# A change to a kernel

A Trainium2 kernel in raw Bass. Each change is traced through the code before it is run; then its result is given, and at the end why.

## The inputs

From the reference program:

~~~python
D_MODEL = 2048
BATCH = 1
SEQ = 256
DEPTH = 2
N_MIXERS = 2
N_ATTN = (DEPTH + 1) // 2
N_REC = DEPTH // 2
HEAD_DIM = 64
N_Q_HEADS = D_MODEL // HEAD_DIM
N_KV_HEADS = 8
GROUP = N_Q_HEADS // N_KV_HEADS
WINDOW = 128
BLOCK = 128
QKV_DIM = (N_Q_HEADS + 2 * N_KV_HEADS) * HEAD_DIM
LRU_WIDTH = D_MODEL
LRU_BLOCKS = 8
LRU_BLOCK_DIM = LRU_WIDTH // LRU_BLOCKS
LRU_CONV = 4
LRU_C = 8.0
D_FF = 3 * D_MODEL
FFN_CONV = 3
EPS = 1e-6
HEAD_DIM_2 = 128
N_HEADS = D_MODEL // HEAD_DIM_2
MIX_WIDTH = N_HEADS * HEAD_DIM_2
A_HEADS = N_HEADS // 2
A_KV_HEADS = max(1, A_HEADS // 4)
A_GROUP = A_HEADS // A_KV_HEADS
A_Q = A_HEADS * HEAD_DIM_2
A_KV = A_KV_HEADS * HEAD_DIM_2
B_HEADS = N_HEADS - A_HEADS
B_QK_DIM = HEAD_DIM_2 // 2
B_V_DIM = HEAD_DIM_2
B_QK2 = B_HEADS * 2 * B_QK_DIM
B_V = B_HEADS * B_V_DIM
GATE_EVEN = A_Q + B_V
IN_EVEN = A_Q + 2 * A_KV + 2 * B_QK2 + B_V + GATE_EVEN
C_HEADS = N_HEADS
C_WIDTH = C_HEADS * HEAD_DIM_2
IN_ODD = 4 * C_WIDTH
GRID_W = 64
def setup_inputs(seed=0):
    out = dict(first_inputs(seed))
    for name, value in second_inputs(seed + 1).items():
        if name != "x":
            out[name + "_2"] = value
    return out
def setup_inputs(seed=0):
    import zlib
    import numpy as np
    out = dict(_drawn_inputs(seed))
    spreads = {}
    factors = {'mix_norm': 4.038,
     'attn_q_gain': 8.0,
     'attn_k_gain': 8.0,
     'attn_sinks': 4.873,
     'rec_conv_b': 4.331,
     'rec_b_a': 8.0,
     'rec_b_i': 8.0,
     'ffn_conv_b': 4.431,
     'ln_even_g_2': 5.967,
     'a_q_norm_g_2': 8.0,
     'a_k_norm_g_2': 8.0,
     'b_lambda_q1_2': 8.0,
     'b_lambda_k1_2': 8.0,
     'b_lambda_q2_2': 41.533,
     'b_lambda_k2_2': 20.734,
     'b_subln_g_2': 8.0,
     'ln_odd_g_2': 8.0,
     'final_norm_g_2': 7.948}
    for name, (base, spread) in spreads.items():
        noise = np.random.default_rng([zlib.crc32(name.encode()), seed]).standard_normal(out[name].shape)
        drawn = base * np.exp(spread * noise) if base else spread * noise
        out[name] = __import__('jax').numpy.asarray(drawn.astype(out[name].dtype))
    for name, factor in factors.items():
        out[name] = (out[name] * factor).astype(out[name].dtype)
    return out
~~~

## The kernel

This version passes the check below. Parts that the changes do not touch are left out, as marked.

~~~python
import math
from contextlib import ExitStack
import concourse.bass as bass
import numpy as np
from concourse import mybir
from concourse.alu_op_type import AluOpType as ALU
F32, F32R = mybir.dt.float32, mybir.dt.float32r
ACT = mybir.ActivationFunctionType
AX = mybir.AxisListType
P = 128
D_MODEL, SEQ = 2048, 256
KT = D_MODEL // P
# ... lines 13 to 23 left out
RING = 4
LEAD = RING - 1
# ... lines 26 to 32 left out
PHASES = ([("attn", 24), ("wo", 16)]
          + [(f"{kind}0{r}", n) for r in range(ROUNDS) for kind, n in (("up", 32), ("down", 16))]
          + [("lru", 40), ("lru_out", 16)]
# ... lines 36 to 38 left out
BASE, TOTAL = {}, 0
for _name, _n in PHASES:
    BASE[_name], TOTAL = TOTAL, TOTAL + _n
# ... lines 42 to 48 left out
ACTS = {"attn": 0, "up00": 16, "up01": 32, "up02": 48, "lru": 64, "up10": 80, "up11": 96, "up12": 112,
# ... lines 50 to 52 left out
CONVS = {"up00": 0, "up01": 32, "up02": 64, "lru": 96, "up10": 112, "up11": 144, "up12": 176}
GELUS = {"up00": 0, "up01": 16, "up02": 32, "lru": 48, "up10": 64, "up11": 80, "up12": 96}
# ... lines 55 to 57 left out
def lru_xy(i, s, branch):
    place = 2 * s + branch
    return BASE["lru"] + (LRU_UNITS * i - 1 + place + (1 if place else 0) if i else place)
def lru_gates(i):
    return BASE["lru"] + (LRU_UNITS * (i + 1) if i + 1 < LRU_BLOCKS else LRU_UNITS * LRU_BLOCKS - 1)
def x_taken(i, s):
    return BASE["lru"] + (LRU_UNITS * i + 3 * s if i else 1 + 2 * s)
def y_taken(i, s):
    return BASE["lru"] + LRU_UNITS * i + (4 if s else 2)
def inputs_taken(i):
    return BASE["lru"] + LRU_UNITS * (i + 1) + (i + 1 < LRU_BLOCKS)
# ... lines 69 to 72 left out
OUT_GROUPS = [slice(0, 2), slice(2, 6), slice(6, 10), slice(10, 14), slice(14, 16)]
SQ_FIRST, SUMS_FIRST = 8, 4
FINALS = ["wo", "down02", "lru_out", "down12", "even_out", "odd_out"]
# ... lines 76 to 80 left out
    def link(self, ins):
        ins.then_inc(self.s, 1)
        self.k += 1
        self.eng.wait_ge(self.s, self.base + self.k)
def repeat(eng, start, stop, body, chain=None):
    before = chain.k if chain else 0
# ... lines 87 to 97 left out
def build(nc, t):
    ctx = ExitStack()
    with ctx:
# ... lines 101 to 104 left out
        def sem(name):
            return ctx.enter_context(nc.semaphore(name))
        raw = sb("raw", [P, 2, D_MODEL])
        w_head = sb("w_head", [P, RING, D_MODEL], F32R)
        w_tail = sb("w_tail", [P, RING, D_MODEL], F32R)
# ... lines 110 to 113 left out
        kv = sb("kv", [P, 8, SEQ])
        lo = sb("lo", [P, 2, SEQ])
        prod = sb("prod", [P, SEQ])
        sq = sb("sq", [P, SEQ])
        rk = sb("rk", [P, SEQ])
        rstd = sb("rstd", [P, SEQ])
# ... lines 120 to 122 left out
        mask = sb("mask", [P, 2 * SEQ])
# ... lines 124 to 128 left out
        lru = sb("lru", [P, KT, 8])
# ... lines 130 to 145 left out
        unit_bank = [pb("unit0"), pb("unit1")]
        ps_norm, ps_s0, ps_s1, ps_t, ps_o, ps_v = (pb(n) for n in ("norm", "s0", "s1", "tr", "o", "v"))
        wide_bank = [*unit_bank, ps_t, ps_v]
        ps_s = [ps_s0, ps_s1]
        score_bank = [*unit_bank, ps_s0, ps_s1]
        out_bank = {"wo": score_bank, "lru_out": wide_bank, "even_out": score_bank, "odd_out": score_bank}
        cst, cst_even, cst_gain, ones_in = sem("cst"), sem("cst_even"), sem("cst_gain"), sem("ones_in")
        x_in = [sem(f"x_in{c}") for c in range(4)]
        h_head, sq_first, sq_last, eps_set = sem("h_head"), sem("sq_first"), sem("sq_last"), sem("eps_set")
# ... lines 155 to 160 stand in the diff
        gelu_in, gelu_done = sem("gelu_in"), sem("gelu_done")
        norm_in, norm_sq, norm_ss, norm_rk = sem("norm_in"), sem("norm_sq"), sem("norm_ss"), sem("norm_rk")
        q_done, vt_in, vt_mm, vt_done = sem("q_done"), sem("vt_in"), sem("vt_mm"), sem("vt_done")
        rot_in, rot_mm = sem("rot_in"), sem("rot_mm")
        s_mm, s_read, negmax_done, exp_done = sem("s_mm"), sem("s_read"), sem("negmax_done"), sem("exp_done")
        p_done, t_mm, pt_done = sem("p_done"), sem("t_mm"), sem("pt_done")
        o_mm, o_read = sem("o_mm"), sem("o_read")
        qn_sq, qn_ss, qn_root, qn_done = sem("qn_sq"), sem("qn_ss"), sem("qn_root"), sem("qn_done")
        gate_in, gate_th, o_turned, gate_half = sem("gate_in"), sem("gate_th"), sem("o_turned"), sem("gate_half")
        lru_tanh, lru_exp, lru_sq, lru_sum, lru_root, lru_d = (
            sem(n) for n in ("lru_tanh", "lru_exp", "lru_sq", "lru_sum", "lru_root", "lru_d"))
        par_in, par_done, lam_in, lam_done = sem("par_in"), sem("par_done"), sem("lam_in"), sem("lam_done")
        even_free, out_tile, out_sem, out_scaled = (sem(n) for n in ("even_free", "out_tile", "out_sem", "out_scaled"))
        act_chain, dve_chain = sem("act_chain"), sem("dve_chain")
        def col(table, *at):
            last = at[-1]
            return table[(slice(None), *at[:-1], slice(last, last + 1) if known(last) else bass.ds(last, 1))]
        block = ctx.enter_context(nc.Block())
        @block.sync
        def _(sp):
# ... lines 181 to 187 left out
            for dst, name in ((halves, "halves"), (ident, "ident"),
                              (fconv, "fconv"), (lru, "lru"), (dims, "dims"), (slopes, "slopes"),
                              (sinks, "sinks"), (mask, "band")):
                sp.dma_start(dst[:], t[name]).then_inc(cst, 16)
            def load(src, u, slot, width=D_MODEL):
                sp.wait_ge(tail_done, u - 1)
# ... lines 194 to 201 left out
            def stream_lru():
                def load_xy(i, s, branch):
                    u = lru_xy(i, s, branch)
                    load(t[("lru_x", "lru_y")[branch]][2 * i + s], u, u)
# ... lines 206 to 215 left out
            for name, _ in PHASES:
                if name == "up10":
                    sp.wait_ge(even_free, 1)
                    for dst, table in ((store[:, S_COS, :], "cos"), (store[:, S_SIN, :], "sin"),
                                       (store[:, S_PERM, 0:P], "perm"), (store[:, S_D:S_D + 2, :], "dist"),
                                       (mask[:, :], "dilated"), (kv[:, 7, :], "lambdas")):
                        sp.dma_start(dst, t[table]).then_inc(cst_even, 16)
                if name == "lru":
# ... lines 224 to 231 left out
        def _(pe):
            def unit(u, slot, src, middle=(), ready=None, early=(), own=None, norm=None):
                bank, freed = own or (unit_bank[slot % 2], u - 1)
                def by_head(k):
                    pe.matmul(bank[:, :], w_head[:, slot, k * P:(k + 1) * P], src[:, k, :], start=k == 0, stop=False)
                def by_tail(k):
                    return pe.matmul(bank[:, 0:SEQ], w_tail[:, slot, k * P:(k + 1) * P], src[:, k, 0:SEQ],
                                     start=False, stop=k == KT - 1)
                pe.wait_ge(head_done, u + 1)
                if not known(u) or u >= 2:
                    pe.wait_ge(bank_free, freed)
                if ready:
                    pe.wait_ge(tail_done, u + 1)
                    for k in range(KT):
                        if k in (0, KT - 2, KT - 1):
                            pe.wait_ge(ready[0], ready[1] - (2 if k == 0 else KT - 1 - k))
                        by_head(k)
                        last = by_tail(k)
                        if k == KT // 2:
                            for part in middle:
                                part()
                        if k == KT - 4 and norm is not None:
                            token_norm(norm)
                else:
                    for k in range(KT):
                        by_head(k)
                        if k == 3:
                            for part in early:
                                part()
                    for part in middle:
                        part()
                    pe.wait_ge(tail_done, u + 1)
                    for k in range(KT):
                        last = by_tail(k)
                last.then_inc(unit_done, 1)
            def out_unit(name, i, j):
                u = i * RING + (BASE[name] + j)
                unit(u, j, act, own=(out_bank[name][j], u - LEAD))
            def token_norm(n):
                pe.wait_ge(acc_done, KT * n)
                pe.matmul(ps_norm[:, 0:SEQ], ones[:, :], acc[:, :], start=True, stop=True).then_inc(ss_done, 1)
# ... lines 273 to 317 left out
            def plain(name, src, ready=None, norm=None):
                def body(i):
                    for j in range(RING):
                        first = known(i) and j == 0
# ... lines 322 to 337 left out
            def first_unit():
# ... lines 339 to 341 left out
                pe.wait_ge(tail_done, 1)
                for k in range(KT):
                    pe.wait_ge(h_done, k + 1)
                    at = slice(k * P, (k + 1) * P)
                    pe.matmul(unit_bank[0][:, :], w_head[:, 0, at], h[:, k, :], start=k == 0, stop=False)
                    last = pe.matmul(unit_bank[0][:, 0:SEQ], w_tail[:, 0, at], h[:, k, 0:SEQ],
# ... lines 348 to 350 left out
                last.then_inc(unit_done, 1)
# ... lines 352 to 357 left out
            for g in range(1, KV_UNITS):
                unit(BASE["attn"] + g, g % RING, h, (trailing(g - 1),))
            def q_scores(t):
                pe.wait_ge(bank_free, BASE["attn"] + KV_UNITS + t + 1)
# ... lines 362 to 364 left out
                for qt in range(QT):
                    for a in range(2):
                        lanes, keys = slice(HD * a, HD * (a + 1)), (qt + 1) * P
# ... lines 368 to 379 left out
            def q_turn(t, a):
                n, bank = 2 * t + a, (ps_t, ps_v)[a]
# ... lines 382 to 386 left out
                for at, (qt, kt) in enumerate(((0, 0), (1, 0), (1, 1))):
                    last = pe.transpose(bank[:, at * P:(at + 1) * P],
# ... lines 389 to 412 left out
            def q_unit(t):
                g = KV_UNITS + t
                u, slot = BASE["attn"] + g, g % RING
                bank = unit_bank[slot % 2]
                pe.wait_ge(tail_done, u + 1)
                pe.wait_ge(bank_free, u - 1)
                for k in range(KT):
                    at = slice(k * P, (k + 1) * P)
                    pe.matmul(bank[:, 0:SEQ], w_head[:, slot, at], h[:, k, 0:SEQ], start=k == 0, stop=False)
                    pe.matmul(bank[:, 0:SEQ], w_head[:, slot, at], h[:, k, SEQ:2 * SEQ], start=False, stop=False)
                    last = pe.matmul(bank[:, 0:SEQ], w_tail[:, slot, at], h[:, k, 0:SEQ],
# ... lines 424 to 427 left out
                last.then_inc(unit_done, 1)
            for t in range(Q_TILES):
                q_unit(t)
            def wo_step(j, k):
                at = slice(k * P, (k + 1) * P)
                pe.matmul(unit_bank[j][:, :], w_head[:, j, at], act[:, k, :], start=k == 0, stop=False)
                return pe.matmul(unit_bank[j][:, 0:SEQ], w_tail[:, j, at], act[:, k, 0:SEQ],
                                 start=False, stop=k == KT - 1)
            for j in range(2):
                pe.wait_ge(tail_done, BASE["wo"] + j + 1)
                pe.wait_ge(bank_free, BASE["wo"] + j - 1)
                for k in range(KT - 1):
                    pe.wait_ge(act_done, k + 1)
                    wo_step(j, k)
                    q_part(Q_TILES + j, k)
            pe.wait_ge(act_done, KT)
            for j in range(2):
                wo_step(j, KT - 1).then_inc(unit_done, 1)
            for j in range(2, RING):
                out_unit("wo", 0, j)
            with pe.Fori(1, UNITS["wo"] // RING) as i:
                for j in range(RING):
# ... lines 450 to 473 stand in the diff
                pe.wait_ge(tail_done, u + 1)
                pe.wait_ge(act_done, ACTS["lru"] + 2 * i + 2)
                if i:
                    pe.wait_ge(bank_free, inputs_taken(i - 1))
                for kind in range(2):
                    out = ps_s[s][:, kind * SEQ:(kind + 1) * SEQ]
                    for k in range(2):
                        c = s * GATE_W // 2 + (2 * kind + k) * P
                        at = slice(c, c + P)
                        a_head, a_tail = act[:, tile0 + k, 0:SEQ], act[:, tile0 + k, SEQ:2 * SEQ]
                        pe.matmul(out, w_head[:, slot, at], a_head, start=k == 0, stop=False)
                        pe.matmul(out, w_head[:, slot, at], a_tail, start=False, stop=False)
                        last = pe.matmul(out, w_tail[:, slot, at], a_head, start=False, stop=k == 1)
                last.then_inc(unit_done if s else gate_half, 1)
# ... lines 488 to 498 left out
            def out_step(j, k):
                at = slice(k * P, (k + 1) * P)
                pe.matmul(wide_bank[j][:, :], w_head[:, j, at], act[:, k, :], start=k == 0, stop=False)
                return pe.matmul(wide_bank[j][:, 0:SEQ], w_tail[:, j, at], act[:, k, 0:SEQ],
                                 start=False, stop=k == KT - 1)
            last = LRU_BLOCKS - 1
            for j in range(3):
                pe.wait_ge(tail_done, b + j + 1)
                pe.wait_ge(bank_free, (x_taken(last, 0), y_taken(last, 0), x_taken(last, 1))[j])
# ... lines 508 to 510 left out
            for k in range(KT - 2, KT):
                pe.wait_ge(lru_d, k + 1)
                for j in range(3):
                    ins = out_step(j, k)
                    if k == KT - 1:
                        ins.then_inc(unit_done, 1)
            unit(b + 3, 3, act, own=(wide_bank[3], y_taken(last, 1)))
# ... lines 518 to 524 left out
            unit(b, 0, h, ready=(h_done, KT * 5), norm=4)
            unit(b + 1, 1, h)
            unit(b + 2, 2, h, (lambda: head_norm(nk, ones),))
            unit(b + 3, 3, h, (lambda: head_norm(nk + 1, ones, (rot_in, 1)),))
            unit(g, 0, h, (lambda: rotate(0, kv[:, 0, :]),))
            unit(g + 1, 1, h)
            unit(g + 2, 2, h, (lambda: rotate(1, kv[:, 1, :]),))
            unit(g + 3, 3, h)
            unit(g + 4, 0, h, (lambda: turn_v(vk, kv[:, 5, :], QS["even_a"]),))
            unit(g + 5, 1, h, (lambda: turn_v(vk + 1, kv[:, 6, :], QS["even_a"]),))
            unit(g + 6, 2, h)
            unit(g + 7, 3, h)
            def a_rotate(n):
                pe.wait_ge(bank_free, BASE["even_a"] + n + 1)
# ... lines 539 to 560 left out
            for n in range(A_HEADS):
                u = BASE["even_a"] + n
                slot, bank = u % RING, unit_bank[u % 2]
                pe.wait_ge(tail_done, u + 1)
                pe.wait_ge(bank_free, u - 1)
                for k in range(KT):
                    at = slice(k * P, (k + 1) * P)
                    pe.matmul(bank[:, 0:SEQ], w_head[:, slot, at], h[:, k, 0:SEQ], start=k == 0, stop=False)
                    pe.matmul(bank[:, 0:SEQ], w_head[:, slot, at], h[:, k, SEQ:2 * SEQ], start=False, stop=False)
                    last = pe.matmul(bank[:, 0:SEQ], w_tail[:, slot, at], h[:, k, 0:SEQ],
# ... lines 571 to 580 left out
                last.then_inc(unit_done, 1)
            def b_scores(n):
# ... lines 583 to 586 left out
                for qt in range(QT):
                    for half in range(2):
                        lanes = slice(64 * half, 64 * (half + 1))
# ... lines 590 to 633 left out
            for j in range(2):
                pe.wait_ge(tail_done, b + j + 1)
                pe.wait_ge(bank_free, b + j - 1)
# ... lines 637 to 646 left out
            for j in range(2):
                even_out_step(j, KT - 1).then_inc(unit_done, 1)
# ... lines 649 to 662 left out
            def odd_head(i, trail):
                u = i * RING + BASE["odd"]
                unit(u, 0, h, (lambda: odd_turn_p(i - 1),) if trail else (), None if trail else (h_done, KT * 6),
                     norm=None if trail else 5)
# ... lines 667 to 678 left out
            for j in range(2):
                pe.wait_ge(tail_done, b + j + 1)
                pe.wait_ge(bank_free, b + j - 1)
# ... lines 682 to 689 left out
            for j in range(2):
                odd_out_step(j, KT - 1).then_inc(unit_done, 1)
# ... lines 692 to 698 left out
            def last_unit(u, slot):
                bank = unit_bank[slot % 2]
                pe.wait_ge(tail_done, u + 1)
                pe.wait_ge(bank_free, u - 1)
# ... lines 703 to 711 left out
                last.then_inc(unit_done, 1)
# ... lines 713 to 722 left out
        def _(a):
            chain = Chain(a, act_chain)
            def split(u, slot, width=D_MODEL):
                slot, r = slot % RING, slot % 2
                a.wait_ge(loaded[r], u * 8 + (16 - 8 * r))
                if not known(u) or u >= RING:
                    a.wait_ge(unit_done, u - 3)
                a.activation(w_head[:, slot, 0:width], raw[:, r, 0:width], ACT.Copy).then_inc(head_done, 1)
            def lo_half(u, slot, bank=None):
                a.wait_ge(unit_done, u + 1)
                if not known(u) or u >= 2:
                    a.wait_ge(bank_free, u - 1)
                a.activation(lo[:, slot % 2, :], (bank or unit_bank[slot % 2])[:, SEQ:2 * SEQ], ACT.Copy).then_inc(lo_done, 1)
# ... lines 736 to 744 left out
            def token_norm(n):
                a.wait_ge(ss_done, n + 1)
                root(rstd[:, :], ps_norm[:, 0:SEQ], 1.0 / D_MODEL, EPS_COL).then_inc(rstd_done, 1)
# ... lines 748 to 769 left out
            def copy_pt(n):
                a.wait_ge(t_mm, n + 1)
                a.activation(prt[:, :], ps_t[:, :], ACT.Copy).then_inc(pt_done, 1)
            def copy_vt(n, dst):
                a.wait_ge(vt_mm, n + 1)
                a.activation(dst, ps_v[:, 0:SEQ], ACT.Copy).then_inc(vt_done, 1)
# ... lines 776 to 779 left out
            split(0, 0)
            a.wait_ge(cst_gain, 16)
            for c in range(4):
                a.wait_ge(x_in[c], 16)
                for m in range(4 * c, 4 * c + 4):
                    a.activation(h[:, m, 0:SEQ], x[:, m, :], ACT.Copy, scale=gains[:, G_MIX0, m:m + 1])\
                        .then_inc(h_head, 1)
            split(1, 1)
            for m in range(SQ_FIRST, KT):
                a.activation(store[:, m, :], x[:, m, :], ACT.Square).then_inc(sq_last, 1)
            split(2, 2)
            lo_half(BASE["attn"], 0)
            a.wait_ge(eps_set, 1)
            token_norm(0)
            for g in range(KV_UNITS):
                if g:
                    step(BASE["attn"] + g, g % RING)
                else:
                    split(BASE["attn"] + LEAD, LEAD)
                if g < RING:
                    head_square(g, prod[:, :])
# ... lines 801 to 808 left out
            def q_square(t):
                a.wait_ge(bank_free, BASE["attn"] + KV_UNITS + t + 1)
# ... lines 811 to 825 left out
            def q_copy(t, s):
                n, bank = 2 * t + s, (ps_t, ps_v)[s]
# ... lines 828 to 831 left out
                a.activation(to, bank[:, 0:3 * P], ACT.Copy).then_inc(pt_done, 1)
            split(BASE["attn"] + KV_UNITS + LEAD, KV_UNITS + LEAD)
            for t in range(Q_TILES):
# ... lines 835 to 840 left out
                if t + 1 < Q_TILES:
                    g = KV_UNITS + t + 1
                    split(BASE["attn"] + g + LEAD, g + LEAD)
# ... lines 844 to 846 left out
            def residual(name):
# ... lines 848 to 851 left out
                def body(i, last=False):
                    for j in range(RING):
                        u = i * RING + (BASE[name] + j)
                        lo_half(u, j, out_bank[name][j] if name in out_bank else None)
                        if not (last and j == RING - 1):
                            split(u + RING, j)
# ... lines 858 to 876 left out
            def ffn(layer, norm):
                stage_split(f"up{layer}0")
                token_norm(norm)
                for r in range(ROUNDS):
                    up(f"up{layer}{r}", layer, r)
                    residual(f"down{layer}{r}")
            residual("wo")
            ffn(0, 1)
            stage_split("lru")
            token_norm(2)
            def xy_split(i, s, branch):
                split(lru_xy(i, s, branch), lru_xy(i, s, branch))
            def gate_split(i):
# ... lines 890 to 895 stand in the diff
                if i:
                    a.wait_ge(bank_free, inputs_taken(i - 1))
                a.activation(kv[:, 2 + s, :], kv[:, s, :], ACT.Identity,
                             scale=lru[:, m, L_W3:L_W3 + 1], bias=lru[:, m, L_B:L_B + 1]).then_inc(conv_init, 1)
            def lru_gelu(i, s):
                a.wait_ge(bank_free, y_taken(i, s))
                a.activation(store[:, 2 * i + s, :], kv[:, 4 + s, :], ACT.Gelu_apprx_tanh).then_inc(gelu_done, 1)
            def lru_tanhs(i):
                for s in range(2):
                    m = 2 * i + s
                    a.wait_ge(*((unit_done, lru_gates(i) + 1) if s else (gate_half, i + 1)))
# ... lines 907 to 918 left out
                    between()
                for s in range(2):
                    m = 2 * i + s
                    a.activation(lo[:, s, :], pr[:, s, 0:SEQ], ACT.Tanh, scale=spl[:, 1, m:m + 1],
                                 bias=spl[:, 1, m:m + 1])
                a.wait_ge(lru_exp, 2 * i + 2)
                for s in range(2):
                    a.activation(kv[:, 6 + s, :], prt[:, s * SEQ:(s + 1) * SEQ], ACT.Square).then_inc(lru_sq, 1)
            def lru_roots(i):
# ... lines 928 to 963 stand in the diff
            lru_decay(i)
            out_split(2)
            lru_roots(i)
            out_split(3)
            a.wait_ge(lru_d, KT)
            residual("lru_out")
            ffn(1, 3)
            stage_split("even_kv")
            token_norm(4)
# ... lines 973 to 976 left out
            split(b + 2 + LEAD, 2 + LEAD)
# ... lines 978 to 980 left out
            split(b + 3 + LEAD, 3 + LEAD)
            head_root(nk + 1, HD2, used=(rot_in, 1))
            lo_half(b + 3, 3)
            for j in range(UNITS["gates"]):
                split(BASE["gates"] + j + LEAD, j + LEAD)
# ... lines 986 to 994 left out
            def a_square(n):
                a.wait_ge(bank_free, BASE["even_a"] + n + 1)
# ... lines 997 to 1002 left out
            def a_exps(n):
                slot = n % 2
                a.wait_ge(negmax_done, SCORES["even_a"] + n + 1)
                for qt in range(QT):
                    at = slice(qt * SEQ, (qt + 1) * SEQ)
# ... lines 1008 to 1011 left out
            split(b + LEAD, b + LEAD)
            for n in range(A_HEADS):
# ... lines 1014 to 1018 left out
                split(b + n + 1 + LEAD, b + n + 1 + LEAD)
            def b_exps(n):
                for half in range(2):
                    a.wait_ge(negmax_done, SCORES["even_b"] + 2 * n + half + 1)
                    for qt in range(QT):
                        at = pr[:, half, qt * SEQ:(qt + 1) * SEQ]
                        last = a.activation(at, at, ACT.Exp, scale=-1.0, bias=nm[:, half, qt:qt + 1],
                                            accum_out=den[:, half, qt:qt + 1])
                    last.then_inc(exp_done, 1)
# ... lines 1028 to 1032 left out
                chain.link(last)
                chain.link(a.activation(q_root[:, 0:QT], o_ss[:, :], ACT.Ln, scale=1.0 / HD2,
                                        bias=lamb[:, SUBLN_COL:SUBLN_COL + 1]))
                a.activation(q_root[:, 0:QT], q_root[:, 0:QT], ACT.Exp, scale=-0.5).then_inc(qn_root, 1)
            def b_step(i, j):
                step(BASE["even_b"] + RING * i + j, j)
            lo_half(BASE["even_b"], 0)
            split(BASE["even_b"] + 1 + LEAD, 1 + LEAD)
            copy_pt(HEADS["even_a"] + A_HEADS - 1)
            lo_half(BASE["even_b"] + 1, 1)
# ... lines 1043 to 1050 stand in the diff
                a.activation(store[:, S_TH, :], store[:, S_G, :], ACT.Tanh, scale=0.5).then_inc(gate_th, 1)
                copy_pt(HEADS["even_b"] + n)
                a.preload_act_table_set(LN_EXP)
                if i < B_HEADS:
# ... lines 1055 to 1063 stand in the diff
            def odd_head(i, trail):
                u = i * RING + BASE["odd"]
                if trail:
                    split(u + LEAD, LEAD)
                if trail:
                    gate_tanh(i - 1 + GATES["odd"], S_G)
                    copy_pt(i - 1 + HEADS["odd"])
                lo_half(u, 0)
                step(u + 1, 1)
                step(u + 2, 2)
                split(u + (3 + LEAD), 3 + LEAD)
# ... lines 1075 to 1078 left out
            token_norm(5)
            odd_head(0, False)
            repeat(a, 1, C_HEADS, lambda i: odd_head(i, True))
            def closing():
                b, n = BASE["odd_out"], KT * FINALS.index("odd_out")
                def finished(i, j):
                    square(i * RING + (n + j), i * RING + j)
                    a.activation(store[:, i * RING + j, :], x[:, i * RING + j, :], ACT.Copy,
                                 scale=col(gains, G_FINAL, i * RING + j)).then_inc(out_scaled, 1)
                def body(i):
                    for j in range(RING):
                        lo_half(i * RING + (b + j), j, out_bank["odd_out"][j])
                        split(i * RING + (b + j + 1 + LEAD), j + 1 + LEAD)
                        finished(i, j)
                split(b + LEAD, LEAD)
# ... lines 1094 to 1103 left out
            token_norm(6)
        @block.vector
        def _(v):
# ... lines 1107 to 1109 left out
            def tail(u, slot, width=D_MODEL):
                slot %= RING
                v.wait_ge(head_done, u + 1)
                v.tensor_tensor(w_tail[:, slot, 0:width], raw[:, slot % 2, 0:width],
                                w_head[:, slot, 0:width].bitcast(F32), ALU.subtract).then_inc(tail_done, 1)
            def stage_tail(name):
                tail(BASE[name] + LEAD, LEAD)
            def product(u, slot, bank=None):
                v.wait_ge(lo_done, u + 1 - no_lo[0])
                v.tensor_tensor(prod[:, :], (bank or unit_bank[slot % 2])[:, 0:SEQ], lo[:, slot % 2, :], ALU.add)\
                    .then_inc(bank_free, 1)
                v.wait_ge(bank_free, u + 1)
            def scaled(dst, scale=1.0):
                return v.scalar_tensor_tensor(dst, prod[:, :], scale, rstd[:, :], ALU.mult, ALU.mult)
# ... lines 1124 to 1126 left out
            def split_h(m, norm):
                gain = col(gains, norm, m)
                link(v.tensor_scalar(h[:, m, 0:SEQ], x[:, m, :], gain, None, ALU.mult))
                v.scalar_tensor_tensor(h[:, m, SEQ:2 * SEQ], x[:, m, :], gain, h[:, m, 0:SEQ].bitcast(F32),
                                       ALU.mult, ALU.subtract).then_inc(h_done, 1)
            def accumulate(n, first):
                v.wait_ge(sq_done, n + 1)
                if first:
                    v.tensor_copy(acc[:, :], sq[:, :]).then_inc(acc_done, 1)
                else:
                    v.wait_ge(acc_done, n)
                    v.tensor_tensor(acc[:, :], acc[:, :], sq[:, :], ALU.add).then_inc(acc_done, 1)
            def front(n, slot, table, slope, sink=None, extra=False, freed=None):
                v.wait_ge(s_mm, n + 1)
                at = pr[:, slot, :]
                if freed is not None:
                    v.wait_ge(t_mm, freed)
                if table is None:
                    v.tensor_copy(at, ps_s[slot][:, :]).then_inc(s_read, 1)
                else:
                    v.scalar_tensor_tensor(at, table, slope, ps_s[slot][:, :], ALU.mult, ALU.add)\
                        .then_inc(s_read, 1)
                v.wait_ge(s_read, n + 1)
                if extra:
                    link(v.tensor_tensor(at, at, mask[:, :], ALU.add))
# ... lines 1152 to 1157 left out
            def back(n, slot, sink=False):
                v.wait_ge(exp_done, n + 1)
                if sink:
                    link(v.tensor_tensor(den[:, slot, :], den[:, slot, :], sk[:, slot, :], ALU.add))
# ... lines 1162 to 1166 left out
            def back_diff(n):
# ... lines 1168 to 1174 left out
                for qt in range(QT):
                    at, other = (pr[:, s, qt * SEQ:(qt + 1) * SEQ] for s in range(2))
                    last = v.scalar_tensor_tensor(at, other, rd[:, 1, qt:qt + 1], at, ALU.mult, ALU.add)
                last.then_inc(p_done, 1)
            def refine(y, width, eps):
                mean = ps_norm[:, SEQ:2 * SEQ]
                v.tensor_scalar(mean, ps_norm[:, 0:SEQ], 1.0 / width, eps, ALU.mult, ALU.add)
                link(v.scalar_tensor_tensor(acc[:, :], y, -0.5, y, ALU.mult, ALU.mult))
                link(v.tensor_tensor(acc[:, :], acc[:, :], mean, ALU.mult))
                link(v.scalar_tensor_tensor(y, acc[:, :], 1.5, y, ALU.add, ALU.mult))
            def token_norm(n):
                v.wait_ge(rstd_done, n + 1)
                refine(rstd[:, :], D_MODEL, EPS)
# ... lines 1188 to 1191 left out
            for c in range(4):
                v.wait_ge(x_in[c], 16)
                for m in range(4 * c, 4 * c + 4):
                    v.wait_ge(h_head, m + 1)
                    v.scalar_tensor_tensor(h[:, m, SEQ:2 * SEQ], x[:, m, :], gains[:, G_MIX0, m:m + 1],
                                           h[:, m, 0:SEQ].bitcast(F32), ALU.mult, ALU.subtract).then_inc(h_done, 1)
# ... lines 1198 to 1224 left out
            for g in range(KV_UNITS):
# ... lines 1226 to 1231 left out
                if g >= RING:
                    scaled(kv[:, g, :]).then_inc(vt_in, 1)
# ... lines 1234 to 1237 left out
                scaled(prod[:, :]).then_inc(norm_in, 1)
# ... lines 1239 to 1241 left out
                v.scalar_tensor_tensor(kv[:, g, :], prod[:, :], dims[:, C_KG:C_KG + 1], rk[:, :], ALU.mult, ALU.mult)\
                    .then_inc(q_done, 1)
                v.wait_ge(q_done, g + 1)
            def q_taken(t):
                g = KV_UNITS + t
                v.wait_ge(unit_done, BASE["attn"] + g + 1)
                v.scalar_tensor_tensor(store[:, t, :], unit_bank[g % 2][:, 0:SEQ], 1.0, rstd[:, :], ALU.mult, ALU.mult)\
                    .then_inc(bank_free, 1)
            def q_normed(t):
                v.wait_ge(qn_root, t + 1)
                v.tensor_scalar(q_mean[:, :], ps_norm[:, 0:2 * QT], 1.0 / HD, EPS, ALU.mult, ALU.add)
                link(v.scalar_tensor_tensor(q_step[:, :], q_root[:, :], -0.5, q_root[:, :], ALU.mult, ALU.mult))
                link(v.tensor_tensor(q_step[:, :], q_step[:, :], q_mean[:, :], ALU.mult))
                v.scalar_tensor_tensor(rq[:, :], q_step[:, :], 1.5, q_root[:, :], ALU.add, ALU.mult).then_inc(qn_done, 1)
                v.wait_ge(qn_done, t + 1)
            def q_front(t, s):
# ... lines 1258 to 1261 left out
                for qt in range(QT):
                    at = slice(qt * SEQ, qt * SEQ + (qt + 1) * P)
                    v.tensor_tensor_reduce(pr[:, s, at], ps_s[s][:, at], mask[:, at], scale=rq[:, 2 * qt + s:2 * qt + s + 1],
                                           scalar=nsinks[:, n:n + 1], op0=ALU.add, op1=ALU.min,
                                           accum_out=nm[:, s, qt:qt + 1])\
                        .then_inc((s_read, negmax_done)[qt], 1)
            def q_back(t, s):
                n = 2 * t + s
                v.wait_ge(exp_done, n + 1)
                link(v.tensor_tensor(den[:, s, :], den[:, s, :], sk[:, s, :], ALU.add))
# ... lines 1272 to 1281 left out
            for t in range(Q_TILES):
                q_taken(t)
                g = KV_UNITS + t
                tail(BASE["attn"] + g + LEAD, g + LEAD)
# ... lines 1286 to 1294 left out
            def residual(name):
                final = name in FINALS
                norm = FINALS.index(name) + 1 if final else 0
                def body(i, last=False):
                    for j in range(RING):
                        u, m = i * RING + (BASE[name] + j), i * RING + j
                        product(u, j, out_bank[name][j] if name in out_bank else None)
                        add = v.tensor_tensor(x[:, m, :], x[:, m, :], prod[:, :], ALU.add)
                        if final:
                            add.then_inc(x_done, 1)
                            v.wait_ge(x_done, m + (KT * (norm - 1) + 1))
                            split_h(m, norm)
                        else:
                            link(add)
                        if not (last and j == RING - 1):
                            tail(u + RING, j)
                        if final:
                            accumulate(m + KT * (norm - 1), known(m) and m == 0)
# ... lines 1313 to 1316 left out
            def convolve(c, y, taps):
                v.wait_ge(conv_init, c + 1)
                for back_by, w in enumerate(taps, 1):
                    ins = v.scalar_tensor_tensor(y[:, back_by:SEQ], kv[:, 0, 0:SEQ - back_by], w,
                                                 y[:, back_by:SEQ], ALU.mult, ALU.add)
# ... lines 1322 to 1324 left out
            def up(name, layer, r):
                def body(i, final=False):
                    for j in range(RING):
# ... lines 1328 to 1330 left out
                        scaled(kv[:, 0, :]).then_inc(conv_in, 1)
                        if not last and not (r == 0 and known(i) and i == 0 and j == 0):
                            tail(u + LEAD, j + LEAD)
# ... lines 1334 to 1343 left out
                        if last:
                            tail(u + LEAD, j + LEAD)
                repeat(v, 0, 32 // RING - 1, body, chain)
                body(32 // RING - 1, True)
            def ffn(layer, norm):
                stage_tail(f"up{layer}0")
                token_norm(norm)
                for r in range(ROUNDS):
                    up(f"up{layer}{r}", layer, r)
                    residual(f"down{layer}{r}")
            residual("wo")
            ffn(0, 1)
            stage_tail("lru")
            token_norm(2)
            def xy_tail(i, s, branch):
                tail(lru_xy(i, s, branch), lru_xy(i, s, branch))
            def gate_tail(i):
                tail(lru_gates(i), lru_gates(i), GATE_W)
# ... lines 1362 to 1372 stand in the diff
                v.wait_ge(conv_init, CONVS["lru"] + m + 1)
                for back_by, w in enumerate((L_W2, L_W1, L_W0), 1):
                    link(v.scalar_tensor_tensor(xb[:, back_by:SEQ], kv[:, s, 0:SEQ - back_by], lru[:, m, w:w + 1],
                                                xb[:, back_by:SEQ], ALU.mult, ALU.add))
                split_act(m, xb).then_inc(act_done, 1)
            def lru_inputs(i):
                for s in range(2):
                    v.wait_ge(lru_tanh, 2 * i + s + 1)
                    last = v.scalar_tensor_tensor(pr[:, s, SEQ:2 * SEQ], pr[:, s, SEQ:2 * SEQ], 1.0, kv[:, 2 + s, :],
                                                  ALU.add, ALU.mult)
                last.then_inc(bank_free, 1)
            def lru_sums(i):
                for s in range(2):
                    v.wait_ge(lru_sq, 2 * i + s + 1)
                    v.scalar_tensor_tensor(kv[:, 6 + s, :], kv[:, 6 + s, :], 1.0, lo[:, s, :], ALU.add, ALU.mult)\
                        .then_inc(lru_sum, 1)
            def lru_scan(i, s):
                m, decay, into = 2 * i + s, prt[:, s * SEQ:(s + 1) * SEQ], pr[:, s, SEQ:2 * SEQ]
                v.wait_ge(lru_root, m + 1)
                v.wait_ge(bank_free, inputs_taken(i))
                link(v.scalar_tensor_tensor(into, kv[:, 6 + s, :], 0.5, into, ALU.mult, ALU.mult))
                link(v.tensor_tensor_scan(kv[:, 6 + s, :], decay, into, 0.0, ALU.mult, ALU.add))
                v.wait_ge(gelu_done, GELUS["lru"] + m + 1)
                link(v.tensor_tensor(into, kv[:, 6 + s, :], store[:, m, :], ALU.mult))
                v.wait_ge(unit_done, lru_gates(i) + 1)
                split_act(m, into).then_inc(lru_d, 1)
            lru_taken(0, 0, 0)
            lru_conv(0, 0)
            xy_tail(1, 0, 0)
            lru_taken(0, 0, 1)
            lru_taken(0, 1, 0)
            lru_conv(0, 1)
            gate_tail(0)
            for i in range(1, LRU_BLOCKS - 1):
                xy_tail(i, 0, 1)
# ... lines 1408 to 1415 stand in the diff
                lru_sums(i - 1)
                lru_taken(i, 0, 1)
                xy_tail(i + 1, 0, 0)
                lru_taken(i, 1, 0)
                lru_scan(i - 1, 0)
                lru_conv(i, 1)
                gate_tail(i)
            i = LRU_BLOCKS - 1
# ... lines 1424 to 1431 stand in the diff
            lru_sums(i - 1)
            lru_taken(i, 0, 1)
            lru_conv(i, 0)
            lru_taken(i, 1, 0)
            lru_conv(i, 1)
            lru_scan(i - 1, 0)
            out_tail(0)
            lru_taken(i, 1, 1)
            lru_scan(i - 1, 1)
# ... lines 1441 to 1453 left out
            def lambda_sums():
                for n in range(2):
                    part = prod[:, 64 * n:64 * (n + 1)]
                    link(v.tensor_tensor(part, kv[:, 7, 128 * n:128 * n + 64],
                                         kv[:, 7, 128 * n + 64:128 * n + 128], ALU.mult))
                    last = v.tensor_reduce(lamb[:, n:n + 1], part, AX.X, ALU.add)
                last.then_inc(lam_in, 1)
                v.wait_ge(lam_in, 1)
            def query_tables():
                v.wait_ge(lam_done, 1)
                link(v.tensor_tensor(lamb[:, 4:5], lamb[:, 3:4], lamb[:, 2:3], ALU.subtract))
                link(v.tensor_scalar(lamb[:, 5:6], lamb[:, 4:5], -LAMBDA_INIT, None, ALU.add))
# ... lines 1466 to 1472 left out
            def rope(n, at, u):
                v.wait_ge(rot_mm, n + 1)
                v.wait_ge(tail_done, u + LEAD + 1)
                v.tensor_tensor(prod[:, :], ps_v[:, 0:SEQ], store[:, S_SIN, :], ALU.mult)
                link(v.tensor_tensor(at, at, store[:, S_COS, :], ALU.mult))
                v.tensor_tensor(at, at, prod[:, :], ALU.add).then_inc(q_done, 1)
                v.wait_ge(q_done, QS["even_kv"] + n + 1)
            stage_tail("even_kv")
            token_norm(4)
            v.wait_ge(cst_even, 96)
            b, nk = BASE["even_kv"], NORMS["even_kv"]
            for j in range(RING):
# ... lines 1485 to 1489 left out
                if j < 2:
                    scaled(kv[:, j, :]).then_inc(norm_in, 1)
                else:
                    scaled(kv[:, 3 + j, :]).then_inc(vt_in, 1)
                if j:
                    tail(b + j + LEAD, j + LEAD)
            head_scaled(nk + 1, kv[:, 1, :], C_AK)
            v.wait_ge(vt_in, VTS["even_kv"] + 2)
            for j in range(UNITS["gates"]):
                product(BASE["gates"] + j, j)
                scaled(a_gate[j]).then_inc(gate_in, 1)
                tail(BASE["gates"] + j + LEAD, j + LEAD)
                v.wait_ge(gate_th, j + 1)
                link(v.scalar_tensor_tensor(a_gate[j], store[:, S_Q + j % 2, :], 1.0, a_gate[j], ALU.add, ALU.mult))
# ... lines 1504 to 1509 left out
            def token_root(n, width, eps, ss, cols):
                v.wait_ge(qn_root, n + 1)
                v.tensor_scalar(q_mean[:, 0:cols], ss, 1.0 / width, eps, ALU.mult, ALU.add)
                link(v.scalar_tensor_tensor(q_step[:, 0:cols], q_root[:, 0:cols], -0.5, q_root[:, 0:cols], ALU.mult, ALU.mult))
                link(v.tensor_tensor(q_step[:, 0:cols], q_step[:, 0:cols], q_mean[:, 0:cols], ALU.mult))
                v.scalar_tensor_tensor(rq[:, 0:cols], q_step[:, 0:cols], 1.5, q_root[:, 0:cols], ALU.add, ALU.mult)\
                    .then_inc(qn_done, 1)
                v.wait_ge(qn_done, n + 1)
            def a_taken(n):
                u = BASE["even_a"] + n
                v.wait_ge(unit_done, u + 1)
                v.scalar_tensor_tensor(store[:, S_Q + n % 2, :], unit_bank[u % 2][:, 0:SEQ], 1.0, rstd[:, :],
                                       ALU.mult, ALU.mult).then_inc(bank_free, 1)
            def a_rope(n):
# ... lines 1524 to 1526 left out
                v.tensor_tensor(prod[:, :], ps_v[:, 0:SEQ], store[:, S_SIN, :], ALU.mult)
                link(v.tensor_tensor(at, at, store[:, S_COSQ, :], ALU.mult))
                v.tensor_tensor(at, at, prod[:, :], ALU.add).then_inc(q_done, 1)
# ... lines 1530 to 1543 left out
            for n in range(A_HEADS):
                u = BASE["even_a"] + n
                a_taken(n)
                tail(u + LEAD, u + LEAD)
# ... lines 1548 to 1564 left out
            def b_taken(i, j):
# ... lines 1566 to 1569 left out
                elif j == 1:
                    scaled(store[:, S_K, :]).then_inc(q_done, 1)
                else:
                    scaled(store[:, S_V if j == 2 else S_G, :]).then_inc(vt_in if j == 2 else gate_in, 1)
# ... lines 1574 to 1606 left out
            def odd_unit(i, j, skip=False):
                u = i * RING + (BASE["odd"] + j)
                v.wait_ge(tail_done, u + LEAD)
# ... lines 1610 to 1612 left out
                elif j == 1:
                    scaled(store[:, S_K, :]).then_inc(q_done, 1)
                else:
                    scaled(store[:, S_V if j == 2 else S_G, :]).then_inc(vt_in if j == 2 else gate_in, 1)
# ... lines 1617 to 1639 left out
            def closing():
                b, n = BASE["odd_out"], KT * FINALS.index("odd_out")
                def body(i):
                    for j in range(RING):
# ... lines 1644 to 1647 left out
                        v.tensor_tensor(x[:, m, :], x[:, m, :], prod[:, :], ALU.add).then_inc(x_done, 1)
# ... lines 1649 to 1653 left out
                for j in range(RING - 1):
# ... lines 1655 to 1658 left out
                    v.tensor_tensor(x[:, m, :], x[:, m, :], prod[:, :], ALU.add).then_inc(x_done, 1)
                    v.wait_ge(x_done, n + m + 1)
                    accumulate(n + m, False)
                v.wait_ge(unit_done, b + KT)
                v.tensor_tensor(x[:, KT - 1, :], x[:, KT - 1, :], unit_bank[1][:, 0:SEQ], ALU.add).then_inc(x_done, 1)
# ... lines 1664 to 1702 left out
def tables(a):
# ... lines 1704 to 1707 left out
    lru = np.concatenate([a["rec_conv_w"][0], a["rec_conv_b"], a["rec_b_a"].reshape(1, -1),
# ... lines 1709 to 1718 left out
def constants():
# ... lines 1720 to 1732 left out
    for p in range(P):
        first = p % (2 * pairs) < pairs
# ... lines 1735 to 1754 left out
~~~

## The check

Each version is built for the chip and then run in the instruction-level simulator with its race detector on. The run must end, and the outputs must be finite and agree with the reference within bounds. A version can fail by a data race, a semaphore race, a deadlock, NaN or inf, wrong values, a read of memory that it has not written, or a refusal by the build. The simulator fills memory that was never written with NaN and refuses most reads of bytes that still belong to an earlier tile.

## Change 1, to the kernel above

~~~diff
--- before.py
+++ after.py
@@ -155,6 +155,7 @@
         loaded = [sem("loaded0"), sem("loaded1")]
         head_done, tail_done, unit_done = sem("head_done"), sem("tail_done"), sem("unit_done")
         lo_done, bank_free = sem("lo_done"), sem("bank_free")
+        lru_lo = sem("lru_lo")
         x_done, sq_done, acc_done, h_done = sem("x_done"), sem("sq_done"), sem("acc_done"), sem("h_done")
         act_done, ss_done, rstd_done = sem("act_done"), sem("ss_done"), sem("rstd_done")
         conv_in, conv_init = sem("conv_in"), sem("conv_init")
@@ -450,24 +451,10 @@
                     out_unit("wo", i, j)
             ffn(0, 1)
             def lru_unit(i, s, branch, first=False):
-                u, bank = lru_xy(i, s, branch), wide_bank[2 * s + branch]
-                slot = u % RING
-                pe.wait_ge(tail_done, u + 1)
-                if i:
-                    pe.wait_ge(bank_free, (y_taken if branch else x_taken)(i - 1, s))
-                else:
-                    pe.wait_ge(bank_free, BASE["lru"] - 1 + branch)
-                for k in range(KT):
-                    if first and k in (0, KT - 2, KT - 1):
-                        pe.wait_ge(h_done, KT * 3 - (2 if k == 0 else KT - 1 - k))
-                    at = slice(k * P, (k + 1) * P)
-                    pe.matmul(bank[:, 0:SEQ], w_head[:, slot, at], h[:, k, 0:SEQ], start=k == 0, stop=False)
-                    pe.matmul(bank[:, 0:SEQ], w_head[:, slot, at], h[:, k, SEQ:2 * SEQ], start=False, stop=False)
-                    last = pe.matmul(bank[:, 0:SEQ], w_tail[:, slot, at], h[:, k, 0:SEQ],
-                                     start=False, stop=k == KT - 1)
-                    if first and k == KT - 4:
-                        token_norm(2)
-                last.then_inc(unit_done, 1)
+                u = lru_xy(i, s, branch)
+                freed = (y_taken if branch else x_taken)(i - 1, s) if i else BASE["lru"] - 1 + branch
+                unit(u, u % RING, h, ready=(h_done, KT * 3) if first else None,
+                     own=(wide_bank[2 * s + branch], freed), norm=2 if first else None)
             def lru_gate(i, s):
                 u, tile0 = lru_gates(i), 2 * i
                 slot = u % RING
@@ -890,6 +877,13 @@
                 split(lru_gates(i), lru_gates(i), GATE_W)
             def out_split(j):
                 split(BASE["lru_out"] + j, j)
+            def lru_lo_half(i, s, branch):
+                n = 4 * i + 2 * s + branch
+                a.wait_ge(unit_done, lru_xy(i, s, branch) + 1)
+                if n >= 2:
+                    a.wait_ge(bank_free, (y_taken if branch else x_taken)(i if s else i - 1, 1 - s))
+                a.activation(mask[:, (n % 2) * SEQ:(n % 2 + 1) * SEQ], wide_bank[2 * s + branch][:, SEQ:2 * SEQ],
+                             ACT.Copy).then_inc(lru_lo, 1)
             def lru_conv(i, s):
                 m = 2 * i + s
                 a.wait_ge(bank_free, x_taken(i, s))
@@ -928,36 +922,48 @@
                 for s in range(2):
                     a.wait_ge(lru_sum, 2 * i + s + 1)
                     a.activation(kv[:, 6 + s, :], kv[:, 6 + s, :], ACT.Sqrt).then_inc(lru_root, 1)
+            lru_lo_half(0, 0, 0)
             lru_conv(0, 0)
             xy_split(1, 0, 0)
+            lru_lo_half(0, 0, 1)
+            lru_lo_half(0, 1, 0)
             lru_conv(0, 1)
             gate_split(0)
             for i in range(1, LRU_BLOCKS - 1):
                 xy_split(i, 0, 1)
+                lru_lo_half(i - 1, 1, 1)
                 lru_gelu(i - 1, 0)
                 lru_gelu(i - 1, 1)
                 xy_split(i, 1, 0)
+                lru_lo_half(i, 0, 0)
                 lru_tanhs(i - 1)
                 xy_split(i, 1, 1)
                 lru_conv(i, 0)
                 lru_decay(i - 1)
+                lru_lo_half(i, 0, 1)
                 xy_split(i + 1, 0, 0)
                 lru_roots(i - 1)
+                lru_lo_half(i, 1, 0)
                 lru_conv(i, 1)
                 gate_split(i)
             i = LRU_BLOCKS - 1
             xy_split(i, 0, 1)
+            lru_lo_half(i - 1, 1, 1)
             lru_gelu(i - 1, 0)
             lru_gelu(i - 1, 1)
             xy_split(i, 1, 0)
+            lru_lo_half(i, 0, 0)
             lru_tanhs(i - 1)
             xy_split(i, 1, 1)
             lru_decay(i - 1, lambda: gate_split(i))
+            lru_lo_half(i, 0, 1)
             lru_conv(i, 0)
             lru_roots(i - 1)
+            lru_lo_half(i, 1, 0)
             lru_conv(i, 1)
             out_split(0)
             lru_gelu(i, 0)
+            lru_lo_half(i, 1, 1)
             out_split(1)
             lru_tanhs(i)
             lru_gelu(i, 1)
@@ -1043,8 +1049,8 @@
             b_step(0, 2)
             for i in range(1, B_HEADS + 1):
                 n = i - 1
+                b_exps(n)
                 split(BASE["even_b"] + RING * n + 3 + LEAD, 3 + LEAD)
-                b_exps(n)
                 copy_vt(VTS["even_b"] + n, store[:, S_VT, :])
                 lo_half(BASE["even_b"] + RING * n + 3, 3)
                 a.wait_ge(gate_in, GATES["even_b"] + n + 1)
@@ -1055,9 +1061,9 @@
                     split(BASE["even_b"] + RING * i + LEAD, LEAD)
                 if i < B_HEADS:
                     lo_half(BASE["even_b"] + RING * i, 0)
-                    split(BASE["even_b"] + RING * i + 1 + LEAD, 1 + LEAD)
                 b_root(n)
                 if i < B_HEADS:
+                    split(BASE["even_b"] + RING * i + 1 + LEAD, 1 + LEAD)
                     lo_half(BASE["even_b"] + RING * i + 1, 1)
                     b_step(i, 2)
             residual("even_out")
@@ -1362,11 +1368,15 @@
             def out_tail(j):
                 tail(BASE["lru_out"] + j, j)
             def lru_taken(i, s, branch):
-                v.wait_ge(unit_done, lru_xy(i, s, branch) + 1)
+                n = 4 * i + 2 * s + branch
+                v.wait_ge(lru_lo, n + 1)
+                if n:
+                    v.wait_ge(bank_free, (x_taken if branch else y_taken)(i - (n % 4 == 0), (s + branch + 1) % 2))
+                link(v.tensor_tensor(prod[:, :], wide_bank[2 * s + branch][:, 0:SEQ],
+                                     mask[:, (n % 2) * SEQ:(n % 2 + 1) * SEQ], ALU.add))
                 if branch and i:
                     v.wait_ge(gelu_done, GELUS["lru"] + 2 * i - 1 + s)
-                v.scalar_tensor_tensor(kv[:, 4 * branch + s, :], wide_bank[2 * s + branch][:, 0:SEQ], 1.0, rstd[:, :],
-                                       ALU.mult, ALU.mult).then_inc(bank_free, 1)
+                scaled(kv[:, 4 * branch + s, :]).then_inc(bank_free, 1)
             def lru_conv(i, s):
                 m = 2 * i + s
                 xb = kv[:, 2 + s, :]
@@ -1408,8 +1418,8 @@
                 lru_taken(i - 1, 1, 1)
                 if i > 1:
                     lru_scan(i - 2, 1)
+                xy_tail(i, 1, 0)
                 lru_taken(i, 0, 0)
-                xy_tail(i, 1, 0)
                 lru_inputs(i - 1)
                 xy_tail(i, 1, 1)
                 lru_conv(i, 0)
@@ -1424,8 +1434,8 @@
             xy_tail(i, 0, 1)
             lru_taken(i - 1, 1, 1)
             lru_scan(i - 2, 1)
+            xy_tail(i, 1, 0)
             lru_taken(i, 0, 0)
-            xy_tail(i, 1, 0)
             xy_tail(i, 1, 1)
             lru_inputs(i - 1)
             gate_tail(i)
~~~

### Trace

**Step 1. Hunks in order.**
- Semaphores: `lru_lo` is added.
- PE `lru_unit`: the body is replaced by a call of `unit(...)`, which writes all 512 columns of `wide_bank[2*s+branch]`.
- ACT: `lru_lo_half` copies columns SEQ:2*SEQ of that bank into a half of `mask` and increments `lru_lo`. Calls are inserted in the LRU schedule.
- ACT even_b: `b_exps(n)` moves above the split of unit 4n+6, and the split of unit 4i+4 moves below `b_root(n)`.
- DVE `lru_taken`: waits `lru_lo`, adds bank and `mask` into `prod`, then `scaled` writes `kv`.
- DVE schedule: `xy_tail(i, 1, 0)` moves above `lru_taken(i, 0, 0)`, twice.

**Step 2. Is the new PE unit the same sum?** The old form put head×h_head, head×h_tail and tail×h_head into columns 0:SEQ. `by_head` puts head×h_head in the low half and head×h_tail in the high half; `by_tail` adds tail×h_head to the low half. The output is 512 fp32, one 2 KiB bank. One `start` at k=0 clears the bank's bits, and the later `by_head` and `by_tail` follow without one, onto written columns. The DVE sum of both halves restores the total.

For the first unit, `ready=(h_done, KT*3)` waits KT*3-2, KT*3-1 and KT*3 at k = 0, 14, 15, and token_norm(2) is issued at k=12, as before. `tail_done` u+1 is waited in both branches. In the first unit, where `tail_done` is waited before any matmul, the added `head_done` wait is implied by it. The arithmetic agrees.

**Step 3. Bank reuse.** With LRU_UNITS = 40/8 = 5, counts relative to BASE are: x00=1, y00=2, x01=3, y01=4, x10=5, inputs0=6, y10=7, x11=8, y11=9, x20=10, inputs1=11; at the end x70=35, inputs6=36, y70=37, x71=38, y71=39, inputs7=40. The DVE emission order gives exactly these.

PE rewrites a bank only after `freed`, incremented by `scaled`. `scaled` follows `link(v.tensor_tensor(...))`, which follows `lru_lo`. Could the ACT read of the high half still run then? No: `v.wait_ge(lru_lo, n + 1)` orders it first, and also keeps ACT and DVE apart in that bank, which the Trainium skill's PSUM page demands for any two engines on a bank and quadrant. The first trip waits BASE-1 and BASE, the last uses of unit0 and unit1 in down02. The lru_out waits 35, 37, 38 and 39 also follow both reads.

**Step 4. `mask` halves.** Copy n writes half n%2, so the reader of n-2 must be done.
- n=2 (0,1,0): waits x_taken(0,0)=1.
- n=4 (1,0,0): waits x_taken(0,1)=3, the take of n=2.
- n=5 (1,0,1): waits y_taken(0,1)=4, n=3.
- n=31 (7,1,1): waits y_taken(7,0)=37, n=29.

All match. The ACT calls run in n order: 0,1,2, then 3,4,5,6 for i=1, up to 31 after `lru_gelu(i, 0)`. So `lru_lo` n+1 means copy n.

Is the table in `mask` still needed? Printed readers are `q_front` in attention and `front(extra)`, which belongs to later stages after "dilated" is loaded. That DMA waits `even_free`; its increment is left out. The same DMA group overwrites `kv[:, 7, :]`, which `lru_scan(7, 1)` uses last, and that scan needs `gelu_done` of (7,1), hence bank_free 39, after the last `mask` read. An `even_free` that protects kv[7] therefore protects `mask` too.

**Step 5. `prod`.** Before overwriting it, take n waits the take of n-1: n=4 gives y_taken(0,1)=4; n=5 gives x_taken(1,0)=5; n=6 gives y_taken(1,0)=7; n=31 gives x_taken(7,1)=38. All correct. Read after write is held by `link`, needed because the VectorE page says its DRAIN does not make such a read safe. Before n=0, down02's readers are waited through `x_done`. Afterwards, lru_out's first `product` follows lru_d and so bank_free 39. Closed at both ends.

`kv[:, 4+s]` is overwritten only after the gelu wait, which still precedes `scaled`; `kv[:, s]` is rewritten after `conv_init` and linked convolutions.

**Step 6. Operands and counts.** The DVE add has one PSUM input; ACT reads PSUM and writes fp32 SBUF; both are legal. The halves are SEQ wide and fit `mask`'s 2*SEQ. A separate semaphore leaves `lo_done - no_lo[0]` unchanged, and `lo`, used by `lru_decay`, is not touched by the new copy.

**Step 7. Does the LRU schedule deadlock? First and middle trips.** Units: x10=4, gates0=5, y10=6, x11=7, y11=8, x20=9. PE call lines are left out; the numbering implies this order.

ACT i=1: split 6 (unit_done 3), copy n=3 (unit_done 4, bank_free 2), gelus (bank_free 2, 4). DVE tails 6, takes n=3, giving 4. ACT splits 7, copies n=4 (unit_done 5). DVE tails 7 before take n=4; head 7 precedes that copy on ACT, so the moved tail matches. tanhs(0) needs gate 5, whose `act_done` comes from conv(0,1), already run. inputs0 gives 6; split 8, tail 8, conv(1,0), decay, sums follow. Copy n=5 needs unit 6, whose tail is done and whose bank is free at 2. Split 9 and roots precede copy n=6; DVE take n=5, tail 9, take n=6, scan(0,0) meet them. Conv(1,1) waits 8, given by take n=6.

At i=2 copy n=7 needs unit 8: tail 8 is done and bank ps_v is free at 4. It repeats without a cycle.

**Step 8. Last trip.** ACT: split 36, copy 27, gelus, split 37, copy 28, tanhs(6), split 38, decay with split 39, copy 29, conv(7,0), roots(6), copy 30, conv(7,1), split 40, gelu(7,0), copy 31. DVE: tail 36, take 27, scan(5,1), tail 37, take 28, tail 38, inputs6, tail 39, sums(6), take 29, conv(7,0), take 30, conv(7,1), scan(6,0), tail 40, take 31. Copy 29 needs unit 36 (bank free at 32). Gelu(7,0) needs 37, from take 29. Copy 31 needs unit 38, bank free at 34. Take 31 needs gelu(6,1), done. No cycle.

**Step 9. even_b moves.** `b_exps(n)` waits `negmax_done` from DVE. If DVE tailed unit 4n+6 before those scores, head 4n+6 would now never come. Likewise `b_root(n)` against the tail of 4i+4. The DVE and PE orders there are left out, so this is not settled. In the printed PE needs, unit 4n+6 belongs to the next head's third unit and 4i+4 to the head after that, both later than the scores and root of head n. Head order on ACT stays 4n+6, 4n+7, 4n+8, so `head_done` counts still name the right unit.

**Step 10. Weighing.** No fault is found in printed lines. The riskiest new access is the reuse of `mask` halves, closed by `a.wait_ge(bank_free, (y_taken if branch else x_taken)(i if s else i - 1, 1 - s))`. The remaining risk is a deadlock in even_b through left-out DVE order. The forecast is a pass.

Verdict before the run: it passes the check (chance of passing: 73 in 100).

### Result

The version passed the check. It also gave the right result on a Trainium2 chip.

## Why change 1 passed

A near version failed with a data race:

~~~text
RaceCondition: Single-core race (core 0)
WRITE(prod) without proper synchronization with prior op READ(prod) which is DVE instruction #1402, but this WRITE is only synchronized with DVE instructions through #1401.
Prior Instruction I-19171 : DVE TensorScalarPtr wait:S[dve_chain]>=452 out=[dt.float32@kv_set+1024:[[2048, 128], [1, 256]]] in=[dt.float32@prod_set:[[256, 128], [1, 256]], 1, dt.float32@rstd_set:[[256, 128], [1, 256]]] op0=AluOpType.mult reverse0=False op1=AluOpType.mult reverse1=False apply_transpose=False is_tensor_scalar_addr=False is_scalar_tensor_tensor=True is_tensor_tensor_scan=False negate_second_output=False  update:S[bank_free]++1
[cut]
~~~

From that version to this one:

~~~diff
--- before.py
+++ after.py
@@ -1371,4 +1371,6 @@
                 n = 4 * i + 2 * s + branch
                 v.wait_ge(lru_lo, n + 1)
+                if n:
+                    v.wait_ge(bank_free, (x_taken if branch else y_taken)(i - (n % 4 == 0), (s + branch + 1) % 2))
                 link(v.tensor_tensor(prod[:, :], wide_bank[2 * s + branch][:, 0:SEQ],
                                      mask[:, (n % 2) * SEQ:(n % 2 + 1) * SEQ], ALU.add))
~~~

The place most easily broken is `prod`. The new take writes it with a linked add, then `scaled` reads it with an increment of `bank_free` but no wait, so without a wait in between the checker sees the next take's add as not ordered after that read. The Trainium skill's PSUM page gives queue order, and its VectorE page gives a DRAIN that does not make a same-engine read after a write safe; neither states a rule for this write after a read, and it is the checker that demands a semaphore here.

The two added lines supply it: `v.wait_ge(bank_free, (x_taken if branch else y_taken)(i - (n % 4 == 0), (s + branch + 1) % 2))`. Relative to BASE, n=1 waits 1, n=2 waits 2, n=3 waits 3, n=4 waits 4, n=5 waits 5, n=6 waits 7: each the count of take n-1.

The near version lacks only those lines. Its message names the prior read: mult, mult with `rstd`, output `kv_set+1024`. With 256 columns per row that is `kv[:, 4, :]`, so branch 1, s 0. The following write of `prod` is likely the add of take (i, 1, 0); the block is likely i=0, where the two takes stand next to each other. Its missing wait is `y_taken(i, 0)`. That a wait is needed there comes from the message; which wait it is comes from the diff.

The `mask` halves have their own waits, two takes back.

The trace in hindsight. The forecast was right. Step 5 decided it: it found that `prod` is overwritten by each take and recounted the wait on take n-1 (4, 5, 7, 38), the very lines the near version lacks. Steps 3 and 4 close the bank and `mask` reuse with counts that recompute. 

Step 9 rested on left-out DVE and PE lines, and step 7 on left-out PE calls; the simulator pass settles both doubts about deadlock for this program, and the chip run gave the right result. Step 4 left open the increment of `even_free`; the pass shows no race there.

To carry over. When a one-instruction take becomes two through a shared scratch buffer, check that each write of the scratch comes behind a wait or an explicit drain that covers the previous reader, also on the same engine, and recount that wait across block boundaries.
